# A change to a kernel

A Trainium2 kernel in raw Bass. Each change is traced through the code before it is run; then its result is given, and at the end why.

## The inputs

From the reference program:

~~~python
D_MODEL = 1024
BATCH = 1
SEQ = 128
DEPTH = 2
DEC_BATCH = 1
DEC_SEQ = 1024
PAST_LEN = 128
GRID_W = 64
HEAD_DIM = 64
D_POOL = D_MODEL // 4
D_ATTN = D_MODEL // 2
D_DELTA = D_MODEL // 4
D_MIX = D_POOL + D_ATTN + D_DELTA
POOL_WINDOWS = (2, 4, 8, 16)
N_POOL_GROUPS = 4
POOL_GROUP_DIM = D_POOL // N_POOL_GROUPS
N_Q_HEADS = D_ATTN // HEAD_DIM
N_KV_HEADS = 2
Q_PER_KV = N_Q_HEADS // N_KV_HEADS
D_KV = N_KV_HEADS * HEAD_DIM
N_DELTA_HEADS = D_DELTA // HEAD_DIM
CONV_K = 4
CHUNK = 64
Q_BLOCK = 128
ROPE_THETA = 10000.0
EPS = 1e-6
IN_WIDTHS = (D_POOL, D_POOL, D_ATTN, D_KV, D_KV, D_ATTN, 3 * D_DELTA, 2 * N_DELTA_HEADS, 2 * N_DELTA_HEADS, D_DELTA)
D_IN = sum(IN_WIDTHS)
kernel_name = "hybrid_pool_gqa_deltanet_diffusion_step"
~~~

The reference program's inputs, by name, type and shape:

~~~text
x_prompt: float32 [1, 128, 1024]
x_sample: float32 [1, 1024, 1024]
cache_attn_k: float32 [1, 2, 128, 2, 64]
cache_attn_v: float32 [1, 2, 128, 2, 64]
state_delta: float32 [1, 2, 2, 4, 64, 64]
c: float32 [1, 1024]
c_ctx: float32 [1024]
w_mod: float32 [2, 1024, 3072]
b_mod: float32 [2, 3072]
norm_pre: float32 [2, 1024]
norm_post: float32 [2, 1024]
w_in: float32 [2, 1024, 2832]
w_out: float32 [2, 1024, 1024]
pool_w: float32 [2, 4, 64, 64]
pool_scale: float32 [2, 256]
q_norm: float32 [2, 64]
k_norm: float32 [2, 64]
conv_w: float32 [2, 4, 768]
a_log: float32 [2, 2, 4]
dt_bias: float32 [2, 2, 4]
o_norm: float32 [2, 64]
~~~

## The kernel

This version passes the check below. Parts that the changes do not touch are left out, as marked.

~~~python
from contextlib import ExitStack
import concourse.bass as bass
from concourse import mybir
F32 = mybir.dt.float32
F32R = mybir.dt.float32r
ALU = mybir.AluOpType
ACT = mybir.ActivationFunctionType
AX_X = mybir.AxisListType.X
AX_XY = mybir.AxisListType.XY
P = 128
DEPTH = 2
D = 1024
KD = D // P
N_LAT, N_CTX = 1024, 128
T = N_LAT + N_CTX
NT = T // P
CTX = NT - 1
GRP = 384
# ... lines 19 to 25 left out
WC = 256
# ... lines 27 to 31 left out
CPAD, CW = 2, 2 + N_LAT + 2 + N_CTX + 1
# ... lines 33 to 47 left out
class Sems:
    def __init__(self, nc, ctx, stage):
        self.nc, self.ctx, self.stage, self.all = nc, ctx, stage, []
    def __call__(self, name):
        s = self.ctx.enter_context(self.nc.semaphore(f"{self.stage}_{name}"))
        self.all.append(s)
        return s
def clear(nc, sems):
    with nc.Block() as block:
        @block.sync
        def _(sp):
            numbers = sorted(s.num for s in sems.all)
            first = numbers[0]
            for n, after in zip(numbers, numbers[1:] + [None]):
                if after != n + 1:
                    sp.sem_clear(range(first, n + 1))
                    first = after
# ... lines 65 to 70 left out
        last = nc.tensor.matmul(out, a_lo(i), b_hi(i), start=False, stop=(i == n - 1))
# ... lines 72 to 81 left out
def enter(nc, io, m, l):
    with ExitStack() as ctx:
        sem = Sems(nc, ctx, "in")
        def sb(name, shape, dt=F32):
            return ctx.enter_context(nc.sbuf_tensor(f"in_{name}", shape, dt))
        with nc.sbuf_tensor("in_w", [P, 2, KD, WC], F32) as wst:
# ... lines 88 to 131 left out
        ps, h_hi, h_lo, z, zc, zu = m["ps"], m["h_hi"], m["h_lo"], m["z"], m["zc"], m["zu"]
# ... lines 133 to 141 left out
        def units(kind, cols, first=False):
            if kind == "tokens":
                return [(t, None) for t in range(NT)]
            if cols == WC and kind == "delta" and first:
# ... lines 146 to 149 left out
        first_of = {kind: products_before([k for _, _, k in CHUNKS].index(kind)) for kind in ("ba", "pool", "tokens")}
# ... lines 151 to 156 left out
        with nc.Block() as block:
# ... lines 158 to 218 left out
            def _(pool):
# ... lines 220 to 275 left out
                for t in range(NT):
                    qk = conv_tile(t, slice(0, 4)).rearrange("p b (h d) -> p b h d", d=HD)
                    nc.gpsimd.tensor_tensor(qk, qk, ssd[:, t, :].rearrange("p (b h) -> p b h", h=2).unsqueeze(3)
                                            .broadcast_to([P, 4, 2, HD]), ALU.mult)
# ... lines 280 to 292 left out
            def _(dve):
# ... lines 294 to 311 left out
                def decays():
# ... lines 313 to 315 left out
                    nc.vector.tensor_tensor(sx[:, 1], ba[:, :, 8:16],
                                            m["dtb"].unsqueeze(1).broadcast_to([P, NT, 8]), ALU.add)
# ... lines 318 to 324 left out
                    nc.vector.scalar_tensor_tensor(out=m["g"][:], in0=sp_[:, 1], scalar=-1.0,
                                                   in1=m["ea"][:].unsqueeze(1).broadcast_to([P, NT, 8]),
# ... lines 327 to 346 left out
                def rotary(t):
# ... lines 348 to 354 left out
                    nc.vector.tensor_tensor(ra, q, ssa[:, t, :].unsqueeze(2).broadcast_to([P, 10, HD]), ALU.mult)
                    dve.drain()
                    parts = ((0, 8, 0), (8, 10, 1))
                    if t == CTX:
                        for (h0, h1, i), w in zip(parts, (m["qn"], m["kn"])):
                            nc.vector.tensor_tensor(q[:, h0:h1], ra[:, h0:h1],
                                                    w.unsqueeze(1).broadcast_to([P, h1 - h0, HD]), ALU.mult)
                        return
                    for h0, h1, i in parts:
                        nc.vector.tensor_tensor(q[:, h0:h1], ra[:, h0:h1],
                                                tab[:, i].unsqueeze(1).broadcast_to([P, h1 - h0, HD]), ALU.mult)
                        for e in range(2):
                            nc.vector.tensor_tensor(
# ... lines 368 to 370 left out
                                .broadcast_to([P, h1 - h0, HD // 2]), ALU.mult)
# ... lines 372 to 381 left out
                def mod_columns(part, bank):
                    return (ps[:, bank, 2 * KD * part:2 * KD * part + 2 * KD].rearrange("p (j c) -> p j c", c=2),
                            b_col[:, KD * part:KD * part + KD].unsqueeze(2).broadcast_to([P, KD, 2]))
# ... lines 385 to 394 left out
                def gate_columns():
# ... lines 396 to 398 left out
                    nc.vector.tensor_tensor(m["gcol"][:], mod[:], npost.unsqueeze(2).broadcast_to([P, KD, 2]), ALU.mult).then_inc(gcol_done, 1)
# ... lines 400 to 413 left out
                nc.vector.scalar_tensor_tensor(out=m["scale"][:], in0=mod[:], scalar=1.0,
                                               in1=npre.unsqueeze(2).broadcast_to([P, KD, 2]), op0=ALU.add, op1=ALU.mult)
# ... lines 416 to 458 left out
            def _(pe):
# ... lines 460 to 477 left out
                def turn_x(t):
# ... lines 479 to 481 left out
                    for k in range(KD):
                        last = nc.tensor.transpose(x_banks(t)[:, k, :], xn[:, t % 2, P * k:P * k + P], m["ident"])
                    last.then_inc(x_turned, 1)
                def extra(n):
# ... lines 486 to 493 left out
                    if n == pool0:
                        pe.wait_ge(gcol_done, 1)
                        pe.wait_ge(emptied, pool0)
                        for t in range(NT):
                            last = nc.tensor.transpose(ps[:, 6, 16 * t:16 * t + 16], m["ba"][:, t * P:t * P + P],
                                                       m["ident"][0:16, 0:16])
# ... lines 500 to 510 left out
                    elif n == tok0 + 1:
                        pe.wait_ge(decay_dve, 2)
                        nc.tensor.transpose(ps[0:NT * 8, 6, 0:P], gc_mix[:].rearrange("p t x -> p (t x)"),
                                            m["ident"]).then_inc(rows_mm, 1)
                    elif turn0 <= n < turn0 + NT:
# ... lines 516 to 522 left out
                        for b in range(6):
                            last = nc.tensor.transpose(ps[:, 6 + b // 4, P * (b % 4):P * (b % 4) + P], conv_tile(t, b), m["ident"])
# ... lines 525 to 557 left out
            def _(act):
                def extra(n):
# ... lines 560 to 563 left out
                    if n == pool0 + 2:
                        act.wait_ge(ba_dve, 1)
                        act.wait_ge(rows_in, 16)
                        nc.scalar.activation(na, na, ACT.Exp)
                        nc.scalar.activation(m["ea"][:], m["alog"], ACT.Exp)
                        act.drain()
                        nc.scalar.activation(sp_, na, ACT.Ln, bias=1.0).then_inc(ba_act, 1)
                    elif n == tok0:
                        act.wait_ge(decay_dve, 2)
                        act.wait_ge(decay_mm, 1)
                        for d in range(2):
                            nc.scalar.activation(m["eg"][:, :, 4 * d:4 * d + 4],
                                                 ps[:, 7, 36 * d:36 * d + 36].rearrange("p (t h) -> p t h", h=4), ACT.Exp)
                        nc.scalar.activation(m["ekd"][:], rest, ACT.Exp)
                        for c in range(2):
                            for half in range(2):
                                src = ps[64 * half:64 * half + 64, 7, 72 + 72 * c:144 + 72 * c]
                                last = nc.scalar.activation(
                                    m["egl"][64 * half:64 * half + 64, c].rearrange("p t d h -> p (t d h)"),
                                    src.rearrange("p (x two) -> p x two", two=2)[:, :, half], ACT.Exp)
                        last.then_inc(decay_act, 1)
                    elif n == tok0 + 1:
                        act.wait_ge(rows_mm, 1)
                        nc.scalar.activation(gc_rows[:], ps[0:NT * 8, 6, 0:P], ACT.Copy).then_inc(rows_done, 1)
                    elif turn0 <= n < turn0 + NT:
                        t = n - turn0
                        act.wait_ge(turned, t + 1)
                        nc.scalar.activation(conv_tile(t, slice(0, 4)), ps[:, 6, :].rearrange("p (b c) -> p b c", c=P), ACT.Copy)
                        nc.scalar.activation(conv_tile(t, slice(4, 6)), ps[:, 7, 0:256].rearrange("p (b c) -> p b c", c=P),
                                             ACT.Copy).then_inc(tok_copied, 1)
# ... lines 594 to 607 left out
                for t in range(NT):
# ... lines 609 to 611 left out
                    nc.scalar.activation(h_f32[:, :, P * t:P * t + P], x_banks(t), ACT.Copy).then_inc(x_copied, 1)
                for g in range(T // GRP):
                    for k in range(KD):
                        tk = slice(GRP * g, GRP * g + GRP)
                        act.wait_ge(modulated, KD * g + k + 1)
                        nc.scalar.activation(h_hi[:, k, tk], h_f32[:, k, tk], ACT.Copy).then_inc(h_high, 1)
                n = gates = 0
                act.wait_ge(padded, 1)
                for i, (c0, cols, kind) in enumerate(CHUNKS):
                    for a, g in units(kind, cols, i == 0):
                        act.wait_ge(product, n + 1)
                        src = ps[:, n % NB, :]
                        if kind == "tokens":
                            nc.scalar.activation(z[:, a, c0 - O_Q:c0 - O_Q + cols], src[:, 0:cols], ACT.Copy).then_inc(emptied, 1)
                        elif kind == "ba":
                            nc.scalar.activation(m["ba"][:, GRP * g:GRP * g + GRP], src[0:16, 0:GRP], ACT.Copy).then_inc(emptied, 1)
# ... lines 628 to 632 left out
                        else:
# ... lines 634 to 636 left out
                            col = pad + GRP * g
                            last = nc.scalar.activation(dst[:, b, col:col + lat], src[:, 0:lat], ACT.Copy)
                            if lat < GRP:
                                last = nc.scalar.activation(dst[:, b, 2 * pad + N_LAT:2 * pad + T], src[:, lat:GRP], ACT.Copy)
# ... lines 641 to 670 left out
def mix_and_project(nc, io, m, l):
    with ExitStack() as ctx:
        sem = Sems(nc, ctx, "delta")
        def sb(name, shape):
            return place_in.enter_context(nc.sbuf_tensor(f"delta_{name}", shape, F32))
# ... lines 676 to 678 left out
        m["of"] = of_memory.enter_context(nc.sbuf_tensor("of", [P, NT, 256], F32))
        place_in = scan_memory
        gq1 = sb("gq1", [P, NT, 6, P])
        S = both("S", [P, S_CTX + 1, 2, HD])
# ... lines 683 to 685 left out
        D = both("D", [P, 2, 2, CHUNK])
        EK = sb("EK", [P, 2, 3 * 8 * CHUNK + 2 * 4 * HD])
        EA = [EK[:, d, 0:24 * CHUNK].rearrange("p (j a x n i) -> p j a x n i", j=3, a=2, x=2, n=2) for d in range(2)]
        kdb = [EK[:, d, 24 * CHUNK:].rearrange("p (j h e) -> p j h e", j=2, h=4) for d in range(2)]
        TR = both("TR", [P, 2, 2, 4, CHUNK])
        X, ML = both("X", [P, 4, CHUNK]), both("ML", [P, 2, 4, CHUNK])
        qg = both("qg", [P, 2, 4, HD])
        UW = both("UW", [P, 2, 4, HD])
        diag = both("diag", [P, 2, 2, 2, CHUNK])
        turn_memory.close()
        scan_memory.close()
        ps, local, of = m["ps"], m["local"], m["of"]
        zc, zu = m["zc"], m["zu"]
        kgn = [m["zz"][:, 6 * CW + 8 * HD * d:6 * CW + 8 * HD * (d + 1)].rearrange("p (j h e) -> p j h e", j=2, h=4) for d in range(2)]
        def token_blocks(t, blocks):
            return zc[:, blocks, cv_col(t):cv_col(t) + P]
        def gqp(d, t):
            x = token_blocks(t, slice(0, 6)) if d == 0 else gq1[:, t]
            return x.rearrange("p (c x) (n e) -> p c x n e", c=2, n=2)
        gb_in = [sem(f"gb_in{i}") for i in range(3)]
        kq_mm, kq_out, gram_mm, ea_out = sem("kq_mm"), sem("kq_out"), sem("gram_mm"), sem("ea_out")
        gb_add, d_exp, r0_done, t0_out = sem("gb_add"), sem("d_exp"), sem("r0_done"), sem("t0_out")
        ml_done, scaled, diag_done, zeroed = sem("ml_done"), sem("scaled"), sem("diag_done"), sem("zeroed")
        au_mm, au_out, o_mm, o_out = sem("au_mm"), sem("au_out"), sem("o_mm"), sem("o_out")
        r_out = [sem(f"r_out{d}") for d in range(2)]
        x_mm, x_out, y_mm, y_out, uw_mm, uw_out, gqp_mm, gq_out, p_out, s_mm, s_done = (
            [sem(f"{n}{d}") for d in range(2)] for n in
            ("x_mm", "x_out", "y_mm", "y_out", "uw_mm", "uw_out", "gqp_mm", "gq_out", "p_out", "s_mm", "s_done"))
        s_in, state_out_done = sem("s_in"), sem("state_out")
        pool_mm, pool_out = sem("pool_mm"), sem("pool_out")
        attn = attention(nc, io, m, l, ctx, attn_memory, au_out, o_out, state_out_done)
# ... lines 717 to 722 stand in the diff
            return local[:, L_LEVEL + LEVELS * d + i, :].unsqueeze(1).unsqueeze(1).broadcast_to([P, 2, 2, CHUNK])
        def heads(bank, off=0):
            return ps[:, bank, off:off + 4 * CHUNK].rearrange("p (h e) -> p h e", e=CHUNK)
        def mixed(x):
            return x.rearrange("p a n e -> p (a n) e")
        def pairs(x):
            return x.rearrange("p (a n) e -> p a n e", a=2)
        def place(h):
            return 2 * (h % 2) + h // 2
        def beside(a, b):
            return bass.AP(tensor=a.tensor, offset=a.offset, ap=[list(a.ap[0]), [b.offset - a.offset, 2], [1, CHUNK]])
        with nc.Block() as block:
            @block.sync
            def _(sp):
                def row_terms(j):
                    if j >= 3:
                        sp.wait_ge(gb_add, 2 * (j - 2))
                    for c in range(2):
                        sp.dma_start(GB[rows(c), j % 3], io["gc_rows"][c, turn_tile(j)].rearrange("x i -> (x i)")
                                     .partition_broadcast(CHUNK)).then_inc(gb_in[j % 3], 16)
                row_terms(0)
                row_terms(1)
                for d in range(2):
                    sp.dma_start(S[d][:, 2], layer(io["state_delta"], l)[4 * HD * d:4 * HD * d + 4 * HD, :]
                                 .rearrange("(pair x) v -> x pair v", x=P)).then_inc(s_in, 16)
                for j in range(2, STEPS):
                    row_terms(j)
                attn["cache"](sp)
                for d in range(2):
# ... lines 752 to 758 left out
            def _(pool):
# ... lines 760 to 762 left out
                def scale_tokens(j, d):
# ... lines 764 to 766 left out
                    def by(x):
                        return (x[:, t, 4 * d:4 * d + 4].rearrange("p (b h) -> p b h", h=2).unsqueeze(3)
                                .broadcast_to([P, 2, 2, HD]))
# ... lines 770 to 775 left out
                def diagonal(j, d):
                    if j >= 2:
                        pool.wait_ge(p_out[d], j - 1)
                    nc.gpsimd.tensor_tensor(
                        diag[d][:, j % 2], local[:, L_ID, :].unsqueeze(1).unsqueeze(1).broadcast_to([P, 2, 2, CHUNK]),
                        m["egl"][:, :, turn_tile(j), d, :].unsqueeze(3).broadcast_to([P, 2, 2, CHUNK]),
# ... lines 782 to 790 left out
                def first_level(j):
# ... lines 792 to 797 left out
                    for d in range(2):
                        r0 = TR[d][:, j % 2, 1]
                        nc.gpsimd.tensor_tensor(r0, local[:, L_ID, :].unsqueeze(1).broadcast_to([P, 4, CHUNK]), r0,
# ... lines 801 to 819 left out
            def _(pe):
# ... lines 821 to 847 left out
                def phase(j, name):
                    t, jj = turn_tile(j), j % 2
                    if name == "kq":
                        if j >= 1:
                            pe.wait_ge(ea_out, 2 * j)
                        for i in range(4):
                            last = nc.tensor.transpose(ps[:, 4, P * i:P * i + P], token_blocks(t, 2 * (1 - i // 2) + i % 2), m["ident"])
# ... lines 855 to 953 left out
                def output(t):
                    n_out = OUTPUT_ORDER.index(t)
# ... lines 956 to 979 left out
            def _(act):
                def copy(dst, src, done):
                    nc.scalar.activation(dst, src, ACT.Copy).then_inc(done, 1)
                def phase(j, name):
                    t, jj = turn_tile(j), j % 2
                    if name == "kq":
                        act.wait_ge(kq_mm, j + 1)
                        copy(KQ[:, jj], ps[:, 4, :].rearrange("p (x c) -> p x c", c=P), kq_out)
                    elif name == "ex":
                        for d in range(2):
                            act.wait_ge(gb_add, 2 * j + d + 1)
                            nc.scalar.activation(D[d][:], D[d][:], ACT.Exp).then_inc(d_exp, 1)
                    elif name[0] == "x":
                        for d in range(2):
                            act.wait_ge(x_mm[d], 5 * j + int(name[1]))
                            copy(X[d][:], heads(d), x_out[d])
                    elif name in ("uw0", "uw1"):
                        d = int(name[2])
                        act.wait_ge(uw_mm[d], j + 1)
                        copy(UW[d][:], ps[:, 6 + d, :].rearrange("p (x h e) -> p x h e", x=2, h=4), uw_out[d])
                    elif name in ("gpq0", "gpq1"):
                        d = int(name[3])
                        act.wait_ge(gqp_mm[d], j + 1)
                        out = token_blocks(t, slice(0, 6)) if d == 0 else gq1[:, t]
                        copy(out.rearrange("p (c x) y -> p c x y", c=2)[:, :, 0:2],
                             ps[:, 6:8, 0:2 * P].rearrange("p c (x y) -> p c x y", y=P), gq_out[d])
                    elif name == "au":
                        act.wait_ge(au_mm, j + 1)
                        copy(of[:, t, :], ps[:, 6, 0:256], au_out)
                def pooled(n):
# ... lines 1010 to 1020 stand in the diff
            @block.vector
            def _(dve):
                def phase(j, name):
                    t, jj = turn_tile(j), j % 2
                    if name == "gb":
                        dve.wait_ge(gb_in[j % 3], 32 * (j // 3 + 1))
                        if j >= 1:
                            dve.wait_ge(ea_out, 2 * j)
                        for d in range(2):
                            nc.vector.tensor_tensor(mixed(D[d][:]), GB[:, j % 3, d].rearrange("p (h i) -> p h i", i=CHUNK),
                                                    m["cmix"][:, t, 4 * d:4 * d + 4].unsqueeze(2).broadcast_to([P, 4, CHUNK]), ALU.add)
                        dve.drain()
                        for d in range(2):
                            nc.vector.tensor_tensor(mixed(D[d][:]), mixed(D[d][:]),
                                                    local[:, L_NEG + d, :].unsqueeze(1).broadcast_to([P, 4, CHUNK]),
                                                    ALU.add).then_inc(gb_add, 1)
                    elif name == "gram":
                        dve.wait_ge(gram_mm, j + 1)
                        for d in range(2):
                            dve.wait_ge(d_exp, 2 * j + d + 1)
                            nc.vector.tensor_tensor(
                                EA[d][:, j % 3].rearrange("p a x n i -> p a x (n i)"),
                                ps[:, 4:6, 0:2 * P].rearrange("p a (x c) -> p a x c", c=P),
                                D[d][:].rearrange("p a n i -> p a (n i)").unsqueeze(2).broadcast_to([P, 2, 2, P]),
                                ALU.mult).then_inc(ea_out, 1)
                    elif name[0] == "y":
                        i = int(name[1])
                        for d in range(2):
                            dve.wait_ge(y_mm[d], 5 * j + i)
# ... lines 1050 to 1090 left out
ATTN_STEPS = [(p, kt) for p, n in enumerate(STEPS_OF) for kt in range(n)]
# ... lines 1092 to 1096 left out
def attention_slots():
    first = [("hi", 0, 0), ("hi", 0, 1), ("hi", 1, 0), ("hi", 1, 1), ("max", 0, 0, None), ("max", 0, 1, None)]
    first += [("max", 1, 0, b) for b in range(4)] + [("max", 1, 1, 0), ("lo", 0, 0), ("max", 1, 1, 1), ("lo", 0, 1), ("max", 1, 1, 2),
# ... lines 1100 to 1126 left out
    return first, [sorted(s, key=lambda x: rank[x[0]]) for s in slots]
def attention(nc, io, m, l, ctx, memory, au_out, o_out, state_out_done):
    sem = Sems(nc, ctx, "attn")
    def sb(name, shape, dt=F32):
        return memory.enter_context(nc.sbuf_tensor(f"attn_{name}", shape, dt))
# ... lines 1132 to 1148 left out
    ps, z, br, of = m["ps"], m["z"], m["br"], m["of"]
    first, slots = attention_slots()
    gate_items = [x for s in slots for x in s if x[0] == "gate"]
    steps, last_pair = slots[:len(ATTN_STEPS)], [x for s in slots[len(ATTN_STEPS):] for x in s]
    turn = {}
    for item in first + [x for s in slots for x in s]:
        if item[0] in ("hi", "lo", "sum", "o"):
# ... lines 1156 to 1218 left out
        for n, item in enumerate(gate_items):
# ... lines 1220 to 1228 left out
    def gpsimd(pool):
        def split(p, i):
            n = ASKS.index((p, i))
# ... lines 1232 to 1290 left out
    def scalar(act, out):
        def copied(what, dst, src, scale=1.0):
            is_turned(act, *what)
            nc.scalar.activation(dst, src, ACT.Copy, scale=scale).then_inc(turn_copied, 1)
        def evict(item):
            if item[0] == "hi":
                _, p, i = item
                copied(item, query_columns(QH[:, p % 3], p, i), turned_columns(slice(0, P), p))
            elif item[0] == "lo":
                _, p, i = item
                r = slice(0, HD + 1)
                copied(item, query_columns(QL[r, p % 2], p, i), turned_columns(r, p))
            elif item[0] == "sum":
                p = item[1]
                if p >= 2:
                    act.wait_ge(o_done, p - 1)
                copied(item, rc[:, p % 2], ps[:, 7, :])
            elif item[0] == "o":
                t = item[1]
                copied(item, br[:, 4:6, t * P:t * P + P], ps[:, 7, 0:256].rearrange("p (b c) -> p b c", c=P), onc[:])
        def exponentials(n):
            for e in range(2):
# ... lines 1313 to 1315 left out
                nc.scalar.activation(pr[:, n % 4, e], ps[:, e, :], ACT.Exp, scale=HD ** -0.5).then_inc(p_done, 1)
        def key_high(j):
            if j == 4:
                act.wait_ge(cache_in, 32)
            for ks, k in keys_of(j):
                last = nc.scalar.activation(khl[:, ks, :, 0:HD].bitcast(F32R), k, ACT.Copy)
            last.then_inc(k_high, 1)
        def query_high(p, i):
            n = ASKS.index((p, i))
            for e in range(2):
                last = nc.scalar.activation(blocks(qhh[:, n % 4, :, HD * e:HD * e + HD], p).bitcast(F32R), queries(p, i), ACT.Copy)
            last.then_inc(q_high, 1)
        def keys_turned(j):
            act.wait_ge(k_turned, j + 1)
            nc.scalar.activation(KH[:, :, 256 * j:256 * j + 256], ps[:, K_BANKS[j], :].rearrange("p (g c) -> p g c", g=2),
                                 ACT.Copy).then_inc(k_act, 1)
        def keys_copied(j):
            act.wait_ge(k_act, j + 1)
            nc.scalar.activation(KO[0:HD, :, 256 * j:256 * j + 256], KH[0:HD, :, 256 * j:256 * j + 256],
                                 ACT.Copy).then_inc(k_copied, 1)
        for j in range(4):
            key_high(j)
        query_high(0, 0)
        keys_turned(0)
        keys_turned(1)
        query_high(0, 1)
        keys_turned(2)
        keys_turned(3)
        key_high(4)
        query_high(1, 0)
        keys_turned(4)
        evict(("hi", 0, 0))
        query_high(1, 1)
        evict(("hi", 0, 1))
        for j in range(3):
            keys_copied(j)
        evict(("hi", 1, 0))
        for j in range(3, 5):
            keys_copied(j)
# ... lines 1355 to 1365 stand in the diff
            for item in items:
                evict(item)
            if n in FIRST_COLUMNS:
                out["branches_high"](act, FIRST_COLUMNS.index(n))
            if n == FIRST_WEIGHTS:
                out["weights_high"](act, 0)
        out["scalar"](act, lambda: evict(("sum", len(PAIRS) - 1)))
    def turn_start(pe, item):
        if turn[item] >= 1:
            pe.wait_ge(turn_copied, turn[item])
        else:
            pe.wait_ge(k_act, len(K_BANKS))
    def query_turn(pe, p, i):
        n = ASKS.index((p, i))
        turn_start(pe, ("hi", p, i))
        pe.wait_ge(q_split, n + 1)
        for blk in range(4):
            last = nc.tensor.transpose(ps[:, 7, P * blk:P * blk + P], qhh[:, n % 4, blk, :], m["ident"])
        last.then_inc(turned, 1)
    def key_turn(pe, j):
        pe.wait_ge(k_split, j + 1)
        if j >= 2:
            pe.wait_ge(k_act, j - 1)
        for g in range(NKV):
            for i in range(2):
                c = 256 * g + P * i
                last = nc.tensor.transpose(ps[:, K_BANKS[j], c:c + P], khl[:, 2 * j + i, g, :], m["ident"])
        last.then_inc(k_turned, 1)
    def turns(pe, s):
        if s in KEY_TURNS:
            key_turn(pe, KEY_TURNS.index(s))
        if s in QUERY_TURNS:
            query_turn(pe, *ASKS[QUERY_TURNS.index(s)])
    def tensor(pe, out):
        def work(item):
            if item[0] == "hi":
                query_turn(pe, *item[1:])
            elif item[0] == "lo":
                _, p, i = item
                n = ASKS.index((p, i))
                turn_start(pe, item)
                pe.wait_ge(mx_read, call_number[p, i, None if p == 0 else 3] + 1)
                for blk in range(4):
                    last = nc.tensor.transpose(ps[0:HD + 1, 7, P * blk:P * blk + P], ql[:, n % 4, blk, 0:HD + 1], m["ident"])
                last.then_inc(turned, 1)
            elif item[0] == "max":
# ... lines 1412 to 1423 left out
                else:
                    col = 256 * i + P * (blk % 2)
                    for c in range(3):
                        last = nc.tensor.matmul(ps[:, bank + c, 0:GRP], QH[:, p % 3, blk // 2, col:col + P],
# ... lines 1428 to 1447 left out
            elif item[0] == "o":
                t = item[1]
                turn_start(pe, item)
                pe.wait_ge(o_ready, t + 1)
                for b in range(2):
                    last = nc.tensor.transpose(ps[:, 7, P * b:P * b + P], of[:, t, P * b:P * b + P], m["ident"])
                last.then_inc(turned, 1)
        def scores(n):
            p, kt = ATTN_STEPS[n]
            k = key_tile(p, kt)
            ks = slice(P * k, P * k + P)
            if n == 0:
                pe.wait_ge(mx_read, early)
                pe.wait_ge(ones_done, 1)
                pe.wait_ge(k_copied, len(K_BANKS))
            if kt == 0:
                is_turn_copied(pe, "lo", p, 1)
            for e in range(2):
                if n >= 1:
                    pe.wait_ge(p_done, 2 * (n - 1) + e + 1)
                g = groups(p)[e]
                nc.tensor.matmul(ps[:, e, :], KH[:, g, ks], QH[:, p % 3, e, :], start=True, stop=False)
                nc.tensor.matmul(ps[:, e, :], KO[0:HD + 1, g, ks], QL[0:HD + 1, p % 2, e, :],
                                 start=False, stop=True).then_inc(st_done, 1)
        def weighted_values(n):
            p, kt = ATTN_STEPS[n]
            if kt == 0 and p >= 2:
                pe.wait_ge(o_done, p - 1)
            pe.wait_ge(p_done, 2 * n + 2)
            for e in range(2):
                nc.tensor.matmul(ps[HD * e:HD * e + HD, 2 + p % 2, :], values(p, kt, e), pr[:, n % 4, e],
# ... lines 1479 to 1486 stand in the diff
        for n, items in enumerate(steps):
            if n + 1 < len(ATTN_STEPS):
                scores(n + 1)
            for item in items:
                work(item)
            weighted_values(n)
        out["tensor"](pe, lambda: work(("sum", len(PAIRS) - 1)))
    def vector(dve, out):
        def maximum(p, i, blk):
            n, a = call_number[p, i, blk], ASKS.index((p, i))
            bank = call_bank(n)
            if blk in (None, 0):
                dve.wait_ge(q_split, a + 1)
            dve.wait_ge(mx_product, n + 1)
            if p == 0:
                nc.vector.tensor_reduce(ql[:, a % 4, :, HD], ps[:, bank, :].rearrange("p (h c) -> p h c", c=P), AX_X,
                                        ALU.max).then_inc(mx_read, 1)
            else:
                nc.vector.tensor_reduce(ql[:, a % 4, blk, HD:HD + 1], ps[:, bank:bank + 3, 0:GRP], AX_XY,
                                        ALU.max).then_inc(mx_read, 1)
        def work(item):
            if item[0] == "max":
                maximum(*item[1:])
            elif item[0] == "recip":
                _, p, i = item
                is_turn_copied(dve, "sum", p)
                x = rc[:, p % 2, P * i:P * i + P]
                nc.vector.reciprocal(x, x).then_inc(recip, 1)
            elif item[0] == "norm":
                p = item[1]
# ... lines 1517 to 1524 left out
                        rows = slice(HD * g, HD * g + HD)
                        for par in range(2):
                            a, b = (x[rows].rearrange("p (n a c) -> p a n c", a=2, c=P)[:, par] for x in (acc, r))
                            last = nc.vector.tensor_tensor(br[HD * par:HD * par + HD, 2 * g:2 * g + 2, P * CTX:P * CTX + P],
                                                           a, b, ALU.mult)
                    last.then_inc(o_done, 1)
            elif item[0] == "gate":
                n = gate_items.index(item)
                dve.wait_ge(g_in[n % 2], 16 * (n // 2 + 1))
                if item == ("gate", 0):
                    dve.wait_ge(o_done, 1)
                    x, g = br[:, 0:4, P * CTX:P * CTX + P], gt[:, n % 2].rearrange("p (e c) -> p e c", c=P)
                else:
                    k, c0, w = gate_columns(item)
                    if len(item) == 2:
                        dve.wait_ge(o_done, item[1] + 1)
                    elif k in (4, 5):
                        is_turn_copied(dve, "o", min(CTX, (c0 + w - 1) // P))
                    x = (br[:, k] if k < 6 else m["pbr"][:, k - 6])[:, c0:c0 + w]
                    g = gt[:, n % 2, 0:w]
                nc.vector.tensor_tensor(x, x, g, ALU.mult).then_inc(gated, 1)
            elif item[0] == "osum":
                dve.wait_ge(o_sq, 1)
                nc.vector.tensor_reduce(oss, osq[:].rearrange("p t (h d) -> p t h d", d=HD), AX_X,
                                        ALU.add).then_inc(o_ss, 1)
            elif item[0] == "oscale":
                t = item[1]
                dve.wait_ge(o_root, 1)
                o = of[:, t].rearrange("p (h d) -> p h d", d=HD)
                nc.vector.tensor_tensor(o, o, oss[:, t].unsqueeze(2).broadcast_to([P, 4, HD]), ALU.mult).then_inc(o_ready, 1)
# ... lines 1555 to 1564 stand in the diff
            if n == FIRST_WEIGHTS:
                out["weights_low"](dve, 0)
        out["vector"](dve, normalize_last)
    def first_columns_gated(eng):
        eng.wait_ge(gated, max(gate_items.index(("gate", 4)), gate_items.index(("gate", 5, 2))) + 1)
    def all_but_last_gated(eng):
        eng.wait_ge(gated, len(gate_items) - 1)
    def all_gated(eng):
        eng.wait_ge(gated, len(gate_items))
    def queries_turned(eng):
        is_turned(eng, "lo", len(PAIRS) - 1, 1)
    def scores_done(eng):
        eng.wait_ge(st_done, 2 * len(ATTN_STEPS))
    def values_done(eng):
        eng.wait_ge(pv_done, 2 * len(ATTN_STEPS))
    return {"cache": cache, "sync": sync, "gpsimd": gpsimd, "scalar": scalar, "turns": turns, "tensor": tensor, "vector": vector,
            "sems": sem, "first_columns_gated": first_columns_gated, "all_but_last_gated": all_but_last_gated, "all_gated": all_gated,
# ... lines 1582 to 1587 stand in the diff
COLS = [slice(0, GRP), slice(GRP, T)]
LATE_ORDER = (0, 1, 2, 4, 5, 6, 7, 3)
W_PLACE = (None, 2, 3, 4, 5, 6, 0, 1)
def out_bank(t):
    return 4 * (t % 2)
def project_out(nc, io, m, l, ctx, attn):
    sem = Sems(nc, ctx, "out")
    def sb(name, shape, dt=F32):
        return ctx.enter_context(nc.sbuf_tensor(f"out_{name}", shape, dt))
    def both(name, shape):
        with nc.sbuf_tensor(f"out_{name}", shape, F32) as raw:
            pass
        return raw, sb(f"{name}_lo", shape, F32R)
    b_early = sb("b_early", [P, KD, GRP], F32R)
    wst0, w_lo0 = both("w0", [P, D])
    sb("gap0", [P, 576])
    b_late = sb("b_late", [P, KD, T - GRP], F32R)
    sb("gap1", [P, 2048])
    wst, w_lo = both("w", [P, KD - 1, D])
    sb("gap2", [P, 672])
    w_hi = sb("w_hi", [P, KD, D], F32R)
    sb("gap3", [P, 256])
    w_hi0 = sb("w_hi0", [P, D], F32R)
    ss, rs, half = sb("ss", [P, NT]), sb("rs", [P, NT]), sb("half", [P, 2])
    flat = m["z"][:].rearrange("p t c -> p (t c)")
    grow = m["zz"][:, 6 * CW:6 * CW + 2 * D].rearrange("p (c d) -> p c d", d=D)
    x = flat[:, 2 * D:4 * D].rearrange("p (i d) -> p i d", d=D)
    y = [flat[:, 4 * D:5 * D], flat[:, 5 * D:6 * D]]
    x_in, y_out = ([sem(f"{n}{i}") for i in range(2)] for n in ("x_in", "y_out"))
    w_in = [sem(f"w_in{k}") for k in range(KD)]
    w_high, w_split, high, low = sem("w_high"), sem("w_split"), sem("high"), sem("low")
    spread, grow_done = sem("spread"), sem("grow_done")
    product, summed, root, scaled, added = (sem(n) for n in ("product", "summed", "root", "scaled", "added"))
    ps, br = m["ps"], m["br"]
# ... lines 1622 to 1642 left out
            w_block(k)
        attn["scores_done"](sp)
        w_block(6)
        w_block(7)
        attn["values_done"](sp)
        for t in range(NT):
            if t >= 2:
                sp.wait_ge(added, t - 1)
            load_x(nc, io, sp, l, t, x[:, t % 2, :], x_in[t % 2])
            if t >= 1:
                sp.wait_ge(added, t)
                sp.dma_start(layer(io["y"], l)[P * (t - 1):P * t, :], y[(t - 1) % 2]).then_inc(y_out[(t - 1) % 2], 16)
        for i in range(2):
            sp.wait_ge(added, NT + i)
            sp.dma_start(layer(io["y"], l)[P * (NT - 1):P * NT, 512 * i:512 * i + 512],
                         y[(NT - 1) % 2][:, 512 * i:512 * i + 512]).then_inc(y_out[(NT - 1) % 2], 16)
        for i in range(2):
            sp.wait_ge(y_out[i], 16 * ((NT + 1 - i) // 2) + (16 if i == (NT - 1) % 2 else 0))
    def branches_high(act, k):
        if k == 0:
            attn["first_columns_gated"](act)
        nc.scalar.activation(b_early[:, k], branch(k)[:, COLS[0]], ACT.Copy).then_inc(high, 1)
    def branches_low(dve, k):
        dve.wait_ge(high, k + 1)
        nc.vector.tensor_tensor(branch_low(k, COLS[0]), branch(k)[:, COLS[0]], b_early[:, k].bitcast(F32),
                                ALU.subtract).then_inc(low, 1)
    def weights_high(act, k):
        act.wait_ge(w_in[k], 16)
        nc.scalar.activation(w_high_part(k), w_raw(k), ACT.Copy).then_inc(w_high, 1)
    def weights_low(dve, k):
# ... lines 1673 to 1681 stand in the diff
                attn["all_gated"](act)
            nc.scalar.activation(b_late[:, k], branch(k)[:, COLS[1]], ACT.Copy).then_inc(high, 1)
        def squares(t):
            act.wait_ge(product, t + 1)
            if t >= 2:
                act.wait_ge(y_out[t % 2], 16 * (t // 2))
            if t == NT - 1:
                nc.scalar.activation(y[t % 2][:, 0:512], ps[:, out_bank(t), :], ACT.Square, accum_out=half[:, 0:1])
                act.wait_ge(product, t + 2)
                nc.scalar.activation(y[t % 2][:, 512:D], ps[:, out_bank(t) + 1, :], ACT.Square,
                                     accum_out=half[:, 1:2]).then_inc(summed, 1)
            else:
                nc.scalar.activation(y[t % 2], banks(t), ACT.Square, accum_out=ss[:, t:t + 1]).then_inc(summed, 1)
        attn["scores_done"](act)
        for k in range(1, KD):
            weights_high(act, k)
        copy_last_sum()
        squares(0)
        attn["values_done"](act)
        attn["all_but_last_gated"](act)
        for k in LATE_ORDER:
            late_high(k)
        for t in range(1, NT):
            squares(t)
    def gpsimd(pool):
        for t in range(NT):
            pool.wait_ge(summed, t + 1)
            if t == NT - 1:
                nc.gpsimd.tensor_tensor(ss[:, t:t + 1], half[:, 0:1], half[:, 1:2], ALU.add)
                pool.drain()
            nc.gpsimd.tensor_scalar(rs[:, t:t + 1], ss[:, t:t + 1], 1.0 / D, EPS, ALU.mult, ALU.add)
            pool.drain()
            nc.gpsimd.tensor_tensor(rs[:, t:t + 1], rs[:, t:t + 1], m["mhalf"][:, 0:1], ALU.pow).then_inc(root, 1)
            if t < NT - 1:
                pool.wait_ge(scaled, t + 1)
                pool.wait_ge(x_in[t % 2], 16 * (t // 2 + 1))
                nc.gpsimd.tensor_tensor(y[t % 2], y[t % 2], x[:, t % 2, :], ALU.add).then_inc(added, 1)
    def vector(dve, normalize_last):
        def scale(t):
            dve.wait_ge(root, t + 1)
            c = 1 if t == CTX else 0
            if t == NT - 1:
                dve.wait_ge(x_in[t % 2], 16 * (t // 2 + 1))
                for i in range(2):
                    part = slice(512 * i, 512 * i + 512)
                    nc.vector.scalar_tensor_tensor(out=y[t % 2][:, part], in0=ps[:, out_bank(t) + i, :], scalar=rs[:, t:t + 1],
                                                   in1=grow[:, c, part], op0=ALU.mult, op1=ALU.mult)
                    dve.drain()
                    nc.vector.tensor_tensor(y[t % 2][:, part], y[t % 2][:, part], x[:, t % 2, part], ALU.add).then_inc(added, 1)
            else:
                nc.vector.scalar_tensor_tensor(out=y[t % 2], in0=banks(t), scalar=rs[:, t:t + 1], in1=grow[:, c, :],
                                               op0=ALU.mult, op1=ALU.mult).then_inc(scaled, 1)
# ... lines 1734 to 1740 stand in the diff
            nc.vector.tensor_tensor(branch_low(k, COLS[1]), branch(k)[:, COLS[1]], b_late[:, k].bitcast(F32),
                                    ALU.subtract).then_inc(low, 1)
# ... lines 1743 to 1753 stand in the diff
        def products(t, k, halves):
            c0 = P * t
            for part in range(3):
                a = branch_low(k, slice(c0, c0 + P)) if part == 2 else b_high(k, c0, c0 + P)
                for i in halves:
                    b = (w_low(k) if part == 1 else w_high_part(k))[:, 512 * i:512 * i + 512]
                    last = nc.tensor.matmul(ps[:, out_bank(t) + i, :], a, b, start=(k == 0 and part == 0),
                                            stop=(k == KD - 1 and part == 2))
            return last
        pe.wait_ge(low, KD)
        for t in range(NT):
            if t >= 2:
                pe.wait_ge(scaled, t - 1)
            if t == 3:
                pe.wait_ge(low, 2 * KD)
            if t == NT - 1:
                for i in range(2):
                    for k in range(KD):
                        last = products(t, k, (i,))
                    last.then_inc(product, 1)
                continue
            for k in range(KD):
                if t == 0:
                    pe.wait_ge(w_split, k + 1)
                last = products(t, k, (0, 1))
                if t == 0 and k == 5:
                    last_sum()
            last.then_inc(product, 1)
    return {"sync": sync, "branches_high": branches_high, "branches_low": branches_low, "scalar": scalar, "gpsimd": gpsimd,
            "vector": vector, "tensor": tensor, "sems": sem, "weights_high": weights_high, "weights_low": weights_low,
            "grow_copy": grow_copy, "spread_rows": spread_rows}
def build(nc, io):
    with ExitStack() as ctx:
        def sb(name, shape, dt=F32):
            return ctx.enter_context(nc.sbuf_tensor(name, shape, dt))
        m = {}
        masks = m["masks"] = sb("masks", [P, N_MASK, P])
        m["ident"] = masks[:, M_ID, :]
        m["mhalf"] = sb("mhalf", [P, 96])
        m["ps"] = ctx.enter_context(nc.psum_tensor("ps", [P, 8, 512], F32))
        for name, shape in (("poolw", [P, 2, P]), ("cols", [P, 66]), ("rows", [P, 208]), ("ea", [P, 8]), ("shift", [P, KD, 2]),
                            ("scale", [P, KD, 2]), ("gcol", [P, KD, 2]), ("g", [P, NT, 8]), ("local", [P, N_LOCAL, CHUNK]),
# ... lines 1796 to 1806 left out
        with nc.sbuf_tensor("zz", [P, zw], F32) as zz:
# ... lines 1808 to 1814 left out
        const_in = ctx.enter_context(nc.semaphore("const_in"))
# ... lines 1816 to 1825 left out
        with nc.Fori(0, DEPTH) as l:
            with ExitStack() as part:
                m["h_hi"] = part.enter_context(nc.sbuf_tensor("h_hi", [P, KD, T], F32R))
                with nc.sbuf_tensor("h_f32", [P, KD, T], F32) as h_f32:
                    m["h_f32"] = h_f32
                m["h_lo"] = part.enter_context(nc.sbuf_tensor("h_lo", [P, KD, T], F32R))
                enter(nc, io, m, l)
            with ExitStack() as part:
                with nc.sbuf_tensor("pbr", [P, 2, T], F32) as pbr:
                    m["pbr"] = pbr
                m["pbr_lo"] = part.enter_context(nc.sbuf_tensor("pbr_lo", [P, 2, T], F32R))
# ... lines 1837 to 1865 left out
def kernel(x_prompt, x_sample, cache_attn_k, cache_attn_v, state_delta, c, c_ctx, w_mod, b_mod, norm_pre, norm_post,
# ... lines 1867 to 1887 left out
    io = {n: nc.dram_tensor(f"in_{n}", v.shape, mybir.dt.from_np(v.dtype), kind="ExternalInput").ap() for n, v in arrays.items()}
    outs = {"y": (DEPTH, T, D), "new_k": (DEPTH, P, NKV * HD), "new_v": (DEPTH, P, NKV * HD),
            "new_state": (DEPTH, 2 * NDH * HD, HD)}
    for n, shape in outs.items():
# ... lines 1892 to 1895 left out
    r = run_bass_kernel_spmd(nc, [{f"in_{n}": np.ascontiguousarray(v) for n, v in arrays.items()}], core_ids=[0]).results[0]
# ... lines 1897 to 1900 left out
~~~

## The check

Each version is built for the chip and then run in the instruction-level simulator with its race detector on. The run must end, and the outputs must be finite and agree with the reference within bounds. A version can fail by a data race, a semaphore race, a deadlock, NaN or inf, wrong values, a read of memory that it has not written, or a refusal by the build. The simulator fills memory that was never written with NaN and refuses most reads of bytes that still belong to an earlier tile. The race detector takes semaphore waits and drains, with what follows from them, as order. Queue order serves between TensorE's matmuls and transposes, except in the row-tile case below; on another engine it does not order a compute instruction's write after an earlier compute instruction's read, whatever the distance. It also counts as data races, when nothing orders them, two engines on one PSUM bank and 32-partition quadrant, reads included; two matmuls from different row tiles of one tiling mode into one bank and quadrant; and two Pool instructions in which different Q7 cores both read or both write the same 16 partitions, the cores being counted from each operand's start partition. A wait on an engine's compute instruction covers its earlier compute instructions. Most reads of SBUF or PSUM bytes last written under another tensor's name are refused, padding included.

## Change 1, to the kernel above

~~~diff
--- before.py
+++ after.py
@@ -717,6 +717,7 @@
         attn_memory.close()
         of_memory.close()
         out = project_out(nc, io, m, l, ctx, attn)
+        warm = ctx.enter_context(nc.sbuf_tensor("warm", [P, 1], F32))
         def rows(c):
             return slice(CHUNK * c, CHUNK * c + CHUNK)
         def level_mask(i, d):
@@ -1010,11 +1011,12 @@
                     act.wait_ge(pool_mm, n + 1)
                     nc.scalar.activation(m["pbr"][:, n // 3, GRP * (n % 3):GRP * (n % 3) + GRP], ps[:, POOL_BANKS[n], 0:GRP], ACT.Copy,
                                          scale=m["psc"][:, n // 3:n // 3 + 1]).then_inc(pool_out, 1)
+                nc.scalar.activation(warm[:], m["ident"][:, 0:1], ACT.Exp)
                 phase(0, "kq")
-                for n in range(3):
+                for n in range(2):
                     pooled(n)
                 phase(0, "ex")
-                for n in range(3, 6):
+                for n in range(2, 6):
                     pooled(n)
                 delta_order(phase, ("kq", "ex"))
                 attn["scalar"](act, out)
@@ -1355,11 +1357,12 @@
         act.wait_ge(on_in, 32)
         evict(("hi", 1, 1))
         act.wait_ge(state_out_done, 32)
-        for q in range(4):
-            out["grow_copy"](act, q)
-        for item in first[4:]:
+        for item in first[4:-1]:
+            if item in SPREADS:
+                out["grow_copy"](act, SPREADS.index(item))
             evict(item)
         exponentials(0)
+        evict(first[-1])
         for n, items in enumerate(steps):
             if n + 1 < len(ATTN_STEPS):
                 exponentials(n + 1)
@@ -1479,8 +1482,8 @@
                                  start=(kt == 0), stop=(kt == STEPS_OF[p] - 1)).then_inc(pv_done, 1)
         for item in first[4:-1]:
             work(item)
-            if item[:3] == ("max", 1, 0):
-                out["spread_rows"](pe, item[3])
+            if item in SPREADS:
+                out["spread_rows"](pe, SPREADS.index(item))
         pe.wait_ge(cache_in, 32)
         scores(0)
         work(first[-1])
@@ -1555,10 +1558,11 @@
         for item in first[4:]:
             work(item)
         def normalize_last():
-            for item in last_pair:
-                work(item)
+            for items in steps[-2:] + [last_pair]:
+                for item in items:
+                    work(item)
         for n, items in enumerate(steps):
-            for item in items:
+            for item in items if n < len(steps) - 2 else []:
                 work(item)
             if n in FIRST_COLUMNS:
                 out["branches_low"](dve, FIRST_COLUMNS.index(n))
@@ -1582,6 +1586,7 @@
             "queries_turned": queries_turned, "scores_done": scores_done, "values_done": values_done}
 FIRST_COLUMNS = range(61, 69)
 FIRST_WEIGHTS = 69
+SPREADS = [("max", 0, 0, None), ("max", 0, 1, None)] + [("max", 1, 0, b) for b in range(4)] + [("max", 1, 1, 0), ("max", 1, 1, 1)]
 K_BANKS = (7, 6, 7, 6, 7)
 KEY_TURNS = (2, 3, 4, 5, 6)
 QUERY_TURNS = (8, 10, 12, 14)
@@ -1673,9 +1678,10 @@
         dve.wait_ge(w_high, k + 1)
         nc.vector.tensor_tensor(w_low(k), w_raw(k), w_high_part(k).bitcast(F32), ALU.subtract).then_inc(w_split, 1)
     def grow_copy(act, q):
-        c, i = divmod(q, 2)
+        c, i = divmod(q, 4)
         act.wait_ge(spread, q + 1)
-        nc.scalar.activation(grow[:, c, 512 * i:512 * i + 512], ps[:, 3, :], ACT.Copy).then_inc(grow_done, 1)
+        nc.scalar.activation(grow[:, c, 256 * i:256 * i + 256], ps[:, 3, 256 * (q % 2):256 * (q % 2) + 256],
+                             ACT.Copy).then_inc(grow_done, 1)
     def scalar(act, copy_last_sum):
         def late_high(k):
             if k == 3:
@@ -1734,7 +1740,7 @@
         for k in range(1, KD):
             weights_low(dve, k)
         normalize_last()
-        dve.wait_ge(grow_done, 4)
+        dve.wait_ge(grow_done, 8)
         scale(0)
         for n, k in enumerate(LATE_ORDER):
             dve.wait_ge(high, KD + n + 1)
@@ -1743,11 +1749,12 @@
         for t in range(1, NT):
             scale(t)
     def spread_rows(pe, q):
-        c, i = divmod(q, 2)
+        c, i = divmod(q, 4)
         if q >= 1:
             pe.wait_ge(grow_done, q)
-        for b in range(4):
-            last = nc.tensor.matmul(ps[:, 3, P * b:P * b + P], m["gcol"][:, 4 * i + b, c:c + 1].broadcast_to([P, P]), m["ident"],
+        for b in range(2):
+            col = 256 * (q % 2) + P * b
+            last = nc.tensor.matmul(ps[:, 3, col:col + P], m["gcol"][:, 2 * i + b, c:c + 1].broadcast_to([P, P]), m["ident"],
                                     start=True, stop=True)
         last.then_inc(spread, 1)
     def tensor(pe, last_sum):
~~~

### Trace

1. The hunks, in order.
 - `warm`, [P, 1] F32, is allocated in `ctx` after `project_out`'s tensors.
 - ACT gains an `Exp` from `m["ident"][:, 0:1]` into `warm`, and `phase(0, "ex")` moves from after three `pooled` calls to after two.
 - ACT's four `grow_copy` calls become one before each `SPREADS` item, and `exponentials(0)` moves ahead of `evict(first[-1])`.
 - PE calls `spread_rows` after each `SPREADS` item.
 - DVE defers the items of `steps[-2:]` into `normalize_last`.
 - `SPREADS` is a new list of eight items.
 - `grow_copy` and `spread_rows` work on 256 columns of PSUM bank 3, and the DVE wait on `grow_done` becomes 8.

2. `warm`. It is written once and never read, so stale bytes cannot be consumed. Its source is the identity mask in SBUF, with ACT writing SBUF, which is legal; `ident` is already the operand of the first `kq` transposes. Could the write hit bytes in use by the scan? `project_out` lays out 12288 + 4096 + 2304 + 24576 + 8192 + 28672 + 2688 + 32768 + 1024 + 4096 = 120704 bytes before `ss`, `rs`, `half`, and `warm` follows those. The printed scan tensors are `of` 9216, `gq1` 27648, the `D` pair 2048, `EK` 16384, the `TR` pair 8192, the `X` pair 2048, and the pairs `ML`, `qg`, `UW`, `diag` at 4096 each. That is 81920 bytes. `S`, `GB`, `KQ` and some others have left-out sizes. About 38 KB would have to hide there for an overlap; two `S` tensors of some twenty 512-byte slots, plus `GB` and `KQ`, take roughly 31 KB. The lines printed show no overlap, but the exact bases are left out, so a small risk of a race remains.

3. `phase(0, "ex")` earlier. It waits `gb_add` 1 and 2. DVE's `gb` for j = 0 waits only `dve.wait_ge(gb_in[j % 3], 32 * (j // 3 + 1))`, that is `gb_in[0]` at 32 from two DMAs. `row_terms(0)` has no wait. Nothing printed makes that chain need `pool_out` at 3. `pooled(2)` then runs after the exponentials with its own `pool_mm` wait. The PE can be held a little longer for bank reuse, not for ever, since ACT's wait is on DVE and SP.

4. Indices of the split rows. With `divmod(q, 4)`, q = 0 gives c 0, i 0: gcol blocks 0 and 1 go to bank 3 columns 0:256 and on to `grow[:, 0, 0:256]`. For q = 3, blocks 6 and 7 go to columns 256:512 and on to `grow[:, 0, 768:1024]`. For q = 4, c is 1 and blocks 0 and 1 go to columns 0:256. For q = 7, blocks 6 and 7 go to `grow[:, 1, 768:1024]`. `grow` column 256·i + 128·b matches gcol block 2·i + b, so all 2048 columns are filled once.

5. Does the half-bank split let PE write one half while ACT reads the other? That would be a collision by bank and quadrant. `if q >= 1: pe.wait_ge(grow_done, q)` makes spread q wait for copy q−1 to finish, so the two alternate. The Trainium skill's PSUM page says that a first matmul clears written bits over the whole bank, but not data. Each of these matmuls is start and stop at once, with no accumulation pending in bank 3, so the clear is harmless.

6. Do the maxima share bank 3 with the added spreads? A max of pair 1 covers `bank + c` for c in 0..2. In the passing code, spreads already sat between `("max", 1, 0, b)` calls with no wait on `mx_read` of their own, so the runs of three there must avoid bank 3; banks 0..2 and 4..6 satisfy that with bank 7 kept for turns. `call_bank` itself is left out, so the banks of the two pair-0 maxima and of `("max", 1, 1, 0)` and `("max", 1, 1, 1)` cannot be read. A function of the call number alone, alternating two runs, closes this, but it is unseen.

7. Is bank 3 free of scan readers at spread 0, now two items earlier? ACT readers are covered, because the max product follows the "hi" evictions, which come after ACT's scan work in its queue. DVE readers of scan results feed later PE products. The waits in the max branch are left out, so a last `o_out` reader in bank 3 cannot be excluded. No printed line puts one there.

8. Could the interleaving deadlock? PE: max 0,0, spread 0, max 0,1, spread 1 (needs `grow_done` 1), on to spread 6 after max 1,1,0 (needs 6), turn lo 0,0, max 1,1,1, spread 7 (needs 7), turn lo 0,1. ACT: copies 0 to 6, evict lo 0,0, copy 7, evict lo 0,1. The orders agree. The max items do nothing in `evict`. ACT holds `state_out_done` first, as before; at worst PE waits at spread 1 for it, and the maxima already issued need only DVE. All eight items precede `first[-1]`, because lo 0,1 and max 1,1,2 come after max 1,1,1.

9. `exponentials(0)` before `evict(first[-1])`. PE issues `scores(0)` before `work(first[-1])`, and scores waits `is_turn_copied(pe, "lo", p, 1)` for pair 0, whose evict is earlier on ACT. So ACT's new order follows PE's. Later, pair 1's `weighted_values` writes bank 3 only after `pe.wait_ge(p_done, 2 * n + 2)`, and that wait covers ACT's earlier grow copies.

10. `grow_done`. Eight increments come from ACT, and DVE waits 8. The changed write stays inside `grow`'s old region in `zz`, after `act.wait_ge(state_out_done, 32)`. The first `scale(0)` follows the wait.

11. Deferred DVE items. `weights_low(1..7)` now runs before the items of the last two steps. It needs `w_high`, ACT's `weights_high` after `scores_done`, and SP's `w_in`. Does anything upstream need a deferred item? `evict(("sum", last))` waits `o_done` at last − 1, the normalisation of two pairs back, and ACT reaches it only after `weights_high`. PE's `last_sum` comes at k = 5 after `w_split` 6, which needs no deferred item. A `gate` in those steps would hold back `gated`, and with it SP's gate loads; one such gate leaves the second-last load wait already met, two could stop SP ahead of the weights. A deferred `oscale` would stop PE. The slot contents and SP's loop are left out, so nothing printed puts either there.

12. Consumers of the deferred results: `attn["all_but_last_gated"](act)` comes after `squares(0)`, which needs `product` 1. That needs all `w_split` and `low` at 8, which DVE gives before `normalize_last`, with `last_sum` and `copy_last_sum` in matching places. `dve.wait_ge(high, KD + n + 1)` follows the deferred work on DVE, so no cycle forms. The order among `gate_items` is kept, so `gated` counts keep their meaning. Buffers `rc` and `gt` were already used by `last_pair` items after `weights_low`, which the gaps in `project_out` seem made to allow; the other slot of `gt` may now be read that late too, and its address is left out.

13. Weighing. The indices, counts and queue orders printed all agree. The riskiest new access is the bank-3 write beside ACT's copy of the other half, closed by `pe.wait_ge(grow_done, q)`. What remains is a possible deadlock through the deferred items, then a race at bank 3 or at `warm`. None of these follows from a printed line, so the forecast is a pass.

Verdict before the run: it passes the check (chance of passing: 66 in 100).

### Result

The version passed the check. It also gave the right result on a Trainium2 chip.

## Why change 1 passed

A near version failed with a data race:

~~~text
PsumBankConflict: PSUM bank conflict (core 0): Activation READ(ps) and the earlier PE WRITE(ps) both use PSUM bank 3, partitions 0-31, and nothing orders them: the earlier instruction is PE instruction #4688 and engine Activation is only synchronized with PE instructions through #4682.
Prior Instruction I-7832 :  PE Matmult out=[dt.float32@ps_set+1920:[[4096, 128], [1, 128]]] in=[dt.float32@masks_set:[[768, 128], [1, 128]], dt.float32@gcol_set+6:[[16, 128], [0, 128]]] start_tensor_calc=True stop_tensor_calc=True tile_size=(128, 128) tile_position=(0, 0)  update:S[out_spread]++1
[cut]
~~~

From that version to this one:

~~~diff
--- before.py
+++ after.py
@@ -1751,6 +1751,6 @@
     def spread_rows(pe, q):
         c, i = divmod(q, 4)
-        if q >= 2:
-            pe.wait_ge(grow_done, q - 1)
+        if q >= 1:
+            pe.wait_ge(grow_done, q)
         for b in range(2):
             col = 256 * (q % 2) + P * b
~~~

The place most easily broken is PSUM bank 3. `spread_rows` fills half the bank per call and `grow_copy` empties half, so consecutive calls touch different columns. That looks like double buffering, but the skill's PSUM page counts conflicts by bank and 32-partition quadrant; disjoint columns of one bank still collide. The deciding rule is therefore on a skill page, and the checker applies it.

`if q >= 1: pe.wait_ge(grow_done, q)` keeps it right: spread q starts only after copies 0 to q−1 have finished, and `act.wait_ge(spread, q + 1)` orders each copy after its spread.

The near version waited only from q = 2, and only for `grow_done` at q − 1. Its message names a PE write at `ps_set+1920`, which is 3·512 + 384, bank 3 columns 384:512, with operand `gcol_set+6`, that is block 3 of c = 0. This is the second matmul of spread 1, I-7832, which had no `grow_done` wait at all there. The Activation read is not printed in full; it is likely copy 0 reading columns 0:256. Copy 0 waits only for spread 0, in keeping with "only synchronized with PE instructions through #4682". The passing version makes spread 1 wait for `grow_done` 1. No chip run of the near version is shown; the skill page reports such overlaps on the chip as real collisions.

The trace in hindsight. The forecast was right. Step 5 decided it, naming the exact wait that the near version weakened. The byte sums of step 2, 120704 and 81920, recount correctly, but the sum leaves out attention's tensors, and its `S`, `GB`, `KQ` estimate is a guess. Steps 6, 7 and 11 rested on left-out lines: `call_bank`, the waits of the max branch, the slot contents and SP's loop. Step 11 also did not test `first_columns_gated` against the deferred items. The result settles these doubts for the simulator: no race at `warm` or bank 3, and no deadlock from the deferred DVE items. The chip run gave the right result.

To carry over. When a copy out of a PSUM bank is split into half-bank pieces, check that each matmul into the bank still waits for the previous copy: disjoint columns of one bank and quadrant are not separate buffers.
